# A change to a kernel

A Trainium2 kernel in raw Bass. Each change is traced through the code before it is run; then its result is given, and at the end why.

## The inputs

From the reference program:

~~~python
D_MODEL = 1024
BATCH = 1
SEQ = 512
DEPTH = 2
GRID_W = 64
CTX_LEN = 256
D_FF = 4 * D_MODEL
N_MOD = 6
MLA_HEADS = 8
QK_NOPE = 64
QK_ROPE = 32
QK_DIM = QK_NOPE + QK_ROPE
V_DIM = 64
MLA_WIDTH = MLA_HEADS * V_DIM
Q_LORA = 256
KV_LORA = 128
AXIS_DIM = QK_ROPE // 2
ROPE_THETA = 10000.0
Q_BLOCK = 128
SM_SCALE = 1.0 / math.sqrt(QK_DIM)
CONF_WIDTH = 256
CONF_K = 31
SC_WIDTH = 256
SC_K = 3
MIX_WIDTH = MLA_WIDTH + CONF_WIDTH + SC_WIDTH
Q_END = Q_LORA
KV_START = Q_END
KV_END = KV_START + KV_LORA
ROPE_END = KV_END + QK_ROPE
CONF_END = ROPE_END + 2 * CONF_WIDTH
IN_WIDTH = CONF_END + 3 * SC_WIDTH
EPS = 1e-6
DN_HEADS = 4
DN_DK = 128
DN_DV = 128
DN_CONV = 4
DN_CHUNK = 64
DN_WIDTH = DN_HEADS * DN_DV
POOL_WINDOWS = (2, 4, 8, 16)
POOL_GROUP = 128
POOL_WIDTH = POOL_GROUP * len(POOL_WINDOWS)
SA_HEADS = 4
SA_HEAD_DIM = 128
SA_WIDTH = SA_HEADS * SA_HEAD_DIM
IDX_HEADS = 4
IDX_DIM = 64
TOPK_MAX = 256
NORM_EPS = 1e-6
N_BRANCH = 3
BRANCH_WIDTH = 512
def setup_inputs(seed=0):
    out = dict(first_inputs(seed))
    for name, value in second_inputs(seed + 1).items():
        if name != "x":
            out[name + "_2"] = value
    return out
def setup_inputs(seed=0):
    import zlib
    import numpy as np
    out = dict(_drawn_inputs(seed))
    spreads = {}
    factors = {'g_q': 7.514,
     'conf_dw_b': 5.848,
     'conf_ln_g': 3.876,
     'conf_ln_b': 8.0,
     'norm_g_2': 3.262,
     'gate_b_2': 8.0,
     'dn_onorm_2': 8.0,
     'q_norm_2': 8.0,
     'k_norm_2': 8.0}
    for name, (base, spread) in spreads.items():
        noise = np.random.default_rng([zlib.crc32(name.encode()), seed]).standard_normal(out[name].shape)
        drawn = base * np.exp(spread * noise) if base else spread * noise
        out[name] = jnp.asarray(drawn.astype(out[name].dtype))
    for name, factor in factors.items():
        out[name] = (out[name] * factor).astype(out[name].dtype)
    return out
~~~

## The kernel

This version passes the check below. Parts that the changes do not touch are left out, as marked.

~~~python
import math
from contextlib import ExitStack
from itertools import chain
import numpy as np
import concourse.bass as bass
from concourse import mybir
L = 2
NH, QD = 8, 96
BIG = 1.0e30
SMALL = -3.0e38
MARK = -3.3e38
SM1 = 1.0 / math.sqrt(96.0)
# ... lines 13 to 27 left out
WN_ADD = ((("T3", 1), ("T4", 1)), (("T1", 1), ("T2", 1)), (("T4", 2),))
# ... lines 29 to 86 left out
        for h, at in enumerate((0, 512, 512)):
# ... lines 88 to 109 left out
    at, out = 0, {}
# ... lines 111 to 114 left out
CONSTS = [("ident", 128), ("r1c", 4 * 16), ("r1s", 4 * 16), ("ut", 128), ("ml", 128), ("mu", 128), ("lev", 7 * 128),
# ... lines 116 to 118 left out
    at, n = places(CONSTS)
# ... lines 120 to 153 left out
class Signal:
    def __init__(self, handle):
        self.h, self.n, self.at, self.total = handle, 0, {}, 0
    def up(self, *events):
        self.n += 1
        for e in events:
            self.at[e] = self.n
        return 1
    def landed(self, *events):
        self.n += 16
        for e in events:
            self.at[e] = self.n
        return 16
# ... lines 167 to 169 left out
    def wait_ge(self, sig, event):
        value = event if isinstance(event, int) else sig.at[event]
        if self.met.get(sig, 0) < value:
            self.met[sig] = value
            self.e.wait_ge(sig.h, value)
class Blank:
    def wait_ge(self, *a, **k):
        return self
    def then_inc(self, *a, **k):
        return self
# ... lines 180 to 182 left out
    def wait_ge(self, sig, event):
        return None
def run(steps):
    for _ in steps:
        pass
def weave(main, side, rate, late=0.0, finish=True):
# ... lines 189 to 203 left out
        for _ in range(at.count(n)):
# ... lines 205 to 208 left out
    for _ in range(n):
# ... lines 210 to 215 left out
    for _ in range(n):
# ... lines 217 to 220 left out
    for _ in range(n):
# ... lines 222 to 224 left out
class Ctx:
    def __init__(self, nc, stack, srcs):
        self.nc, self.stack, self.src = nc, stack, srcs
# ... lines 228 to 232 left out
        self.offs, at = [], 0
# ... lines 234 to 259 left out
        self.place, self.before, last, n = {}, {}, [None] * (2 * NS), 0
# ... lines 261 to 267 left out
    def fetches(self):
        at = {item: n for n, item in enumerate(self.order)}
        def free(item):
# ... lines 271 to 302 left out
        parts = [(kind, (*u, q) if kind == "m" else u) for kind, u in self.order if (kind, u) not in first and kind != "p"
# ... lines 304 to 317 left out
        at = self.offs[self.of[("wn", n, g, name)][0]]
# ... lines 319 to 324 left out
    def wn_full(self, n, name):
        f, half = {"11": (0, 0), "T3": (1, 0), "21": (1, 0), "T4": (1, 1), "T1": (0, 1), "T2": (0, 0), "22": (1, 0)}[name]
# ... lines 327 to 334 left out
        at = self.of[(key, n, h)].index(u) if key == "wo" and h == 0 else 4
        nt = 2 if n == "c0" else 4
# ... lines 337 to 349 left out
    def bank(self, key):
        return self.BK[self.where[key]]
    def pair(self, key):
        n = self.where[key]
        return self.PS[:, 512 * n:512 * n + 1024]
    def at(self, off, shape, dt=F32):
        self.names += 1
        return self.nc.alloc_sbuf_tensor_at(f"t{self.names}", shape, dt, offset=off)
    def row(self, off, shapes, dt=F32):
        out = []
        for shape in shapes:
            out.append(self.at(off, shape, dt))
            off += (4 * int(np.prod(shape[1:])) + 31) // 32 * 32
        return out, off
    def memory(self):
        C1, NC1 = places(COLS1)
        C2, NC2 = places(COLS2)
        R2, NR2 = places(ROWS2)
        CC, NCC = places(CONSTS)
        self.C1, self.C2, self.R2, self.CC = C1, C2, R2, CC
        self.PS = self.stack.enter_context(self.nc.psum_tensor("ps", [128, 4096], F32))
# ... lines 371 to 373 left out
        parts = [self.row(a + 16384 * n, [[128, 2, 512]] * 2)[0] for n in (0, 1)]
        (self.AH, self.AL), a = self.row(a, [[128, 8, 512]] * 2, F32R)
        self.RAW, a = self.row(a, [[128, 1024]] * NR)
# ... lines 377 to 384 stand in the diff
                [128, L, 2, 8, 2], [128, L, 2, 256], [128, 16]])
        one = a
# ... lines 387 to 390 left out
        more, _ = self.row(mix, [[128, 2, 512]] * 4)
# ... lines 392 to 394 left out
        (self.Z8, self.QTM, self.CV, self.S2), early = self.row(
            mix, [[128, 2048], [128, 4, 768], [128, 2, 512], [128, 2, 512]])
        (xn0, self.ZC, tm, self.U, self.H2), a = self.row(
            early, [[128, 512], [128, 256], [128, 1024], [128, 2, 542], [128, 2, 514]])
        (self.ZT,), a = self.row(a, [[128, 3, 512]])
        self.TP, _ = self.row(a, [[128, 4, 2, 8]] * 4)
        (self.J,), a = self.row(a, [[128, 256]])
        self.RT, a = self.row(a, [[128, 8, 2, 8]] * 4)
# ... lines 403 to 408 stand in the diff
        assert a <= self.top, (a, self.top)
        self.XN, self.TM = {"mix": xn0}, {"mix": tm}
        self.Y, self.ROW = {}, {}
        (self.Y["c0"], self.ROW["c0"]), _ = self.row(mix + 8192, [[128, 2, 1024], [128, 1024]])
        (x0, x1, tm), _ = self.row(one + 13056 + 4096, [[128, 512], [128, 512], [128, 1024]])
        self.XN["c1"], self.TM["c1"] = x0, tm
        (self.Y["l0"], self.ROW["l0"]), a = self.row(one, [[128, 4, 1024], [128, 1024]])
        assert a <= ring
        self.Y["l1"], self.ROW["l1"] = self.Y["l0"], self.ROW["l0"]
        self.BH, self.BL, self.R3 = {}, {}, {}
        for n, off, T in (("mc0", mix, 256), ("ml0", ring, 512), ("ml1", ring, 512)):
# ... lines 420 to 423 left out
            assert a <= self.top, (a, self.top)
        tail = two - 4 * sum(((int(np.prod(shape)) + 7) // 8 * 8 for shape in
                              ((NCC,), (L, NC2), (L, NR2), (16,), (64,), (64,), (L, 24)))) + 4 * self.CC["ut"][0]
# ... lines 427 to 432 stand in the diff
        (self.M, self.SZ, self.WI, self.BE, self.GG, self.GX, self.GC, self.EA, self.SM), a = self.row(
            two, [[128, 8, 512], [128, 4, 512]] + [[128, 4, 4]] * 5 + [[128, 4], [128, 4, 332]])
# ... lines 435 to 437 left out
        (self.XN["two"], self.TM["two"]), _ = self.row(a, [[128, 512], [128, 1024]])
        self.TQ, _ = self.row(a, [[128, 512]] * 2)
        (self.ST,), a = self.row(a, [[128, 4, 128]])
        self.D = []
        for _ in range(2):
# ... lines 443 to 445 left out
        late = a
# ... lines 447 to 467 left out
        nt = 2 if n[0] == "c" else 4
# ... lines 469 to 488 left out
def pe_program(P, c):
# ... lines 490 to 494 left out
    free, kept = {n: () for n in range(8)}, set()
# ... lines 496 to 499 left out
        free[n] = freed
    def bank(ring, key, *freed, held=False):
        n = next(n for n in ring if n not in kept)
        ring.remove(n)
        ring.append(n)
        if held:
            kept.add(n)
        opened(n, freed)
        c.where[key] = n
        return c.BK[n]
# ... lines 510 to 512 left out
    def pair(ring, key, *freed):
        n = next(n for n in ring if n % 2 == 0 and n + 1 in ring)
        for m in (n, n + 1):
            ring.remove(m)
            ring.append(m)
            opened(m, freed)
        c.where[key] = n
        return c.pair(key)
# ... lines 521 to 524 left out
    def product_gemm(stage, mode, parts, T, w, tiles, ready, freed, banks=(0, 1, 2, 3), bs=None):
        aH, aL = parts
        bs = bs or range(T // 128 if mode == "TM" else w // 128)
        for kh, u in enumerate(c.of[stage]):
# ... lines 529 to 587 left out
        x, nt, scale, shift, scratch, prev, read = prep_of(c, n)
        turns([B[:, 128 * t:128 * t + 128] for t in range(nt)], [x[:, t, 128 * k:128 * k + 128] for t in range(nt)],
              ("pt", n, k))
    def prep(n):
        x, nt, scale, shift, scratch, prev, read = prep_of(c, n)
        ks = prep_order(n)
# ... lines 594 to 600 stand in the diff
        turned_x(n, ks[2], bank(main, ("pt", n, ks[2]), (dve, ("pl", n, ks[2]))))
        yield 0
        B = bank(main, ("rb", n), (act, ("rb", n)))
        P.wait_ge(pool, ("rstd", n))
        for t in range(nt):
            m = p.matmul(B[:, 128 * t:128 * t + 128], c.st[:, 8 + t:9 + t].to_broadcast([128, 128]), ident,
# ... lines 607 to 648 left out
    def row_of(n, i, m, s, at=None):
        if at is None:
            Q = pair(main, ("row", n), (act, ("row", n)))
        else:
# ... lines 653 to 655 left out
            Q = c.pair(("row", n))
        P.wait_ge(pool, ("gp", i, m))
        for j in range(8):
            m_ = p.matmul(Q[:, 128 * j:128 * j + 128], c.GP[:, i, m, j, s:s + 1].to_broadcast([128, 128]), ident,
                          start=True, stop=True)
        m_.then_inc(product.h, product.up(("row", n)))
    def attention(n, nk, nt, tail):
        rope = n[0] == "l"
        heads = [6, 7]
        k0s = list(range(0, nk, 4))
# ... lines 666 to 672 stand in the diff
            turns([Q[0:96, 128 * t:128 * t + 128] for t in range(nt)],
                  [c.QTM[:, t, 96 * h:96 * h + 96] for t in range(nt)], ("qt", n, h))
            turns([Q[0:64, 512 + 128 * j:640 + 128 * j] for j in range(min(4, nk))],
                  [c.KTM[:, j, 64 * h:64 * h + 64] for j in range(min(4, nk))], ("kt", n, h, 0))
        def load_rest(h):
            done(("head", n, h))
            if h and nk <= 4:
                return
            Q = c.pair(("head", n, h))
# ... lines 682 to 687 left out
            if h == 0:
                for k0 in k0s:
                    c.where[("kr", n, k0)] = 4 + k0 // 4
                    opened(4 + k0 // 4, ((dve, ("ktr", n, "r", k0)),))
                    R = c.bank(("kr", n, k0))
                    turns([R[0:96, 128 * j:128 * j + 128] for j in range(min(4, nk - k0))],
                          [c.KTM[:, k0 + j, 448:544] for j in range(min(4, nk - k0))], ("kt", n, "r", k0))
        def logits(u):
            h, t = divmod(u, nt)
            b = h % 2
            nh = (nk + 1) // 2 * 128
            Q = pair([2 * (u % 3), 2 * (u % 3) + 1], ("u", n, u), (act, ("pT", n, u)),
# ... lines 700 to 707 stand in the diff
        def turn(u):
            Q = c.pair(("u", n, u))
            P.wait_ge(act, ("ex", n, u))
            turns([Q[:, 128 * j:128 * j + 128] for j in range(nk)],
                  [c.PP[u % 2][:, 128 * j:128 * j + 128] for j in range(nk)], ("pT", n, u))
        def valued(u):
            h, t = divmod(u, nt)
            Q = c.pair(("u", n, u))
# ... lines 716 to 755 left out
    def put(n, c0, t, ring):
        B = bank(ring, ("put", n, c0, t), (dve, ("ml", n, c0, t)))
        if c0:
            src = c.M1
            P.wait_ge(pool, ("m1", n, t))
            P.wait_ge(gemm, ("end", ("sb", n)))
        else:
            nt = 4 if n[0] == "l" else 2
            src = c.Z8[:, 512 * t:512 * t + 512]
# ... lines 765 to 779 left out
    def mix(n):
        nt = 2 if n[0] == "c" else 4
        T = 128 * nt
        t_off, nk = (0, 2) if n[0] == "c" else (2, 6)
        rope, short = n[0] == "l", n == "c1"
        z = c.latent(n)
        AT = (c.AH, c.AL)
# ... lines 787 to 805 left out
        if not short:
# ... lines 807 to 815 left out
            for t in range(nt):
                Q = pair(ring, ("q", n, t), (act, ("q", n, t)))
# ... lines 818 to 829 left out
        for t in range(nt):
            Q = pair(ring, ("kv", n, t), (act, ("k", n, t)), (dve, ("v", n, t)))
# ... lines 832 to 837 left out
    def heads(n):
        nt, nk = (2, 2) if n[0] == "c" else (4, 6)
        tail = conv_tail(n, nt, [6, 7])
# ... lines 841 to 843 left out
        nt = 2 if n[0] == "c" else 4
# ... lines 845 to 849 left out
        nt = 2 if n[0] == "c" else 4
# ... lines 851 to 854 left out
        i, nt = LAYER[n], 2 if n[1] == "c" else 4
# ... lines 856 to 920 left out
    def chunk(i, n, D, turn_of):
        cs = slice(128 * n, 128 * n + 128)
        qT, kT, vb = (c.F[j][:, :, cs] for j in range(3))
        kn, T, Lm, LT, AT, TT, X = D[0:7]
# ... lines 925 to 964 left out
        for s in range(1, 7):
            w = 1 << s
            def half(ap, h, odd):
# ... lines 968 to 1064 left out
        for _ in range(10):
# ... lines 1066 to 1093 left out
    def scores(i):
        for t in range(1, 4):
            nk, cs = 128 * (t + 1), slice(128 * t, 128 * t + 128)
            for h in range(4):
                B = bank(side, ("ds", i, t, h), (dve, ("acc", i, t, h)))
                P.wait_ge(act, ("ix", i, 2))
                half = slice(64 * (h % 2), 64 * (h % 2) + 64)
# ... lines 1101 to 1152 left out
    def small(i, bs, ready, *j):
        return product_gemm(("sm", i, *j), "TM", (c.AH, c.AL), 512, 332, 8, ready, lambda b: ((act, ("sm", i, b)),),
# ... lines 1155 to 1161 stand in the diff
        yield from beside(weave(small(i, (0, 1), pairs[0], 0), first, 1.0), only(second, 3), ((7, 8, 8), (6, 7, 8))[i])
        onward(second, 2)
# ... lines 1164 to 1207 left out
    keys = onward(mix("c1"), 8)
# ... lines 1209 to 1220 left out
    ahead = [prep_pair("d1", 0)]
# ... lines 1222 to 1234 left out
        for _ in range(late):
# ... lines 1236 to 1245 left out
def act_program(A, c):
    a = A.e
    loaded, inputs, gemm, turned, product = c.s["loaded"], c.s["inputs"], c.s["gemm"], c.s["turned"], c.s["product"]
    w_hi, act, dve, pool = c.s["w_hi"], c.s["act"], c.s["dve"], c.s["pool"]
    upto = [0]
    def cut(u, ahead=AHEAD):
        while upto[0] < len(c.cut) and c.spos[c.cut[upto[0]]] <= c.spos[u] + ahead:
# ... lines 1253 to 1256 left out
            if isinstance(w, tuple):
                A.wait_ge(c.s_sum[w[3]], ("sum", *w[1:4]))
                a.activation(c.hi(w), c.wn_from(w), ACT.Copy).then_inc(w_hi.h, w_hi.up(("cut", w)))
# ... lines 1260 to 1262 left out
            if c.units[w][0][0] == "wo" and w == c.of[c.units[w][0]][2] and c.units[w][0][2] == 0:
                n = c.units[w][0][1]
                A.wait_ge(turned, ("ob", n, NH * (2 if n == "c0" else 4) - 1))
            A.wait_ge(c.s_of(w), ("raw", w))
            a.activation(c.hi(w), c.raw(w), ACT.Copy).then_inc(w_hi.h, w_hi.up(("cut", w)))
    def product_gemm(stage, nb, tiles, take, bs=None):
        for kh, u in enumerate(c.of[stage]):
# ... lines 1270 to 1276 left out
    def mods(i, lo, hi):
        for g in range(lo, hi):
# ... lines 1279 to 1281 left out
            a.activation(c.MROW[g % 2][0:98, :], c.bank(("mod", i, g))[0:98, 0:128], ACT.Copy).then_inc(
                act.h, act.up(("mrow", i, g)))
            yield
    def norm_rows():
        for i in range(L):
            A.wait_ge(product, ("ln", i))
            a.activation(c.LN[:, i, :, :].rearrange("p a b -> p (a b)"), c.bank(("ln", i)), ACT.Copy).then_inc(
                act.h, act.up(("ln", i)))
    def squares(n):
# ... lines 1291 to 1297 stand in the diff
            if t:
                A.wait_ge(act, ("ss", n, t - 1))
            a.activation(junk[:, :], x[:, t, :], ACT.Square, accum_out=c.st[:, t:t + 1]).then_inc(
                act.h, act.up(("ss", n, t)))
            yield 0
    def half_squares(h, ts=range(4)):
        for t in ts:
# ... lines 1305 to 1307 left out
            a.activation(c.TM["two"][:, 0:512], c.X[:, t, 512 * h:512 * h + 512], ACT.Square,
                         accum_out=c.st[:, 4 * h + t:4 * h + t + 1]).then_inc(act.h, act.up(("ss", "d1", h, t)))
            yield 0
    def prep(n, squared=False):
        x, nt, scale, shift, scratch, prev, read = prep_of(c, n)
        T = 128 * nt
        def high(k):
# ... lines 1315 to 1318 left out
            if shift is None:
                a.activation(c.AH[:, k, 0:T], B, ACT.Copy).then_inc(act.h, act.up(("ph", n, k)))
# ... lines 1321 to 1328 left out
        a.activation(c.XN[scratch][:, 0:T], c.bank(("rb", n))[:, 0:T], ACT.Copy).then_inc(act.h, act.up(("rb", n)))
# ... lines 1330 to 1341 left out
    def squares_d0(ts):
        for t in ts:
# ... lines 1344 to 1346 left out
            a.activation(c.TM["ml1"][:, :], c.X[:, t, :], ACT.Square, accum_out=c.st[:, t:t + 1]).then_inc(
                act.h, act.up(("ss", "d0", t)))
            yield
    def prep_pair(n, j):
        cols = slice(256 * j, 256 * j + 256)
        def high(k):
            A.wait_ge(dve, ("pn", n, k, j))
            a.activation(c.AH[:, k, cols], c.bank(("pt", n, k, j))[:, 0:256], ACT.Copy).then_inc(
# ... lines 1355 to 1363 left out
        a.activation(c.XN[scratch][:, cols], c.bank(("rb", n, j))[:, 0:256], ACT.Copy).then_inc(
# ... lines 1365 to 1373 left out
    def row_of(n):
        if n[0] != "m":
            A.wait_ge(product, ("o", n, NH * (2 if n[0] == "c" else 4) - 1))
        A.wait_ge(product, ("row", n))
        a.activation(c.ROW[n][:, :], c.pair(("row", n)), ACT.Copy).then_inc(act.h, act.up(("row", n)))
    def attention(n, nk, nt, tail):
        def load_head(h):
            A.wait_ge(turned, ("qt", n, h))
            if h >= 2:
# ... lines 1383 to 1388 stand in the diff
            lg = c.pair(("u", n, u)).rearrange("p (a n) -> p a n", a=2)[:, :, 0:nh]
            A.wait_ge(dve, ("nm", n, u))
# ... lines 1391 to 1394 left out
        def turn(u):
# ... lines 1396 to 1400 left out
            a.activation(PT[:, 0:e], c.pair(("u", n, u))[:, 0:e], ACT.Copy).then_inc(act.h, act.up(("pT", n, u)))
        def finish(t):
            A.wait_ge(dve, ("o", n, (NH - 1) * nt + t))
# ... lines 1404 to 1409 left out
        A.wait_ge(turned, ("zT", n, 2))
        if n[0] == "l":
# ... lines 1412 to 1423 stand in the diff
                finish(u - 3 - n_u + nt)
# ... lines 1425 to 1428 left out
            if u % nt == 1 and u // nt + 1 < NH:
# ... lines 1430 to 1432 left out
    def put(n, c0, t):
        A.wait_ge(dve, ("pg", n, c0, t))
        a.activation(c.AH[:, c0:c0 + 4, 128 * t:128 * t + 128],
                     c.bank(("put", n, c0, t)).rearrange("p (c n) -> p c n", c=4), ACT.Copy).then_inc(
            act.h, act.up(("mh", n, c0, t)))
    def conv_tail(n, nt):
        for t in range(nt):
# ... lines 1440 to 1443 left out
            a.activation(c.M1[:, :], c.bank(("ct", n, t)), ACT.Copy).then_inc(act.h, act.up(("m1", n, t)))
# ... lines 1445 to 1462 left out
        i, nt = LAYER[n], 2 if n[0] == "c" else 4
# ... lines 1464 to 1541 left out
    def heads(n):
        nt, nk = (2, 2) if n[0] == "c" else (4, 6)
        tail = conv_tail(n, nt)
# ... lines 1545 to 1554 left out
    def mlp(n, ahead, rate, sums=iter(())):
        nt = 2 if n[1] == "c" else 4
# ... lines 1557 to 1596 left out
        def part(g, name):
# ... lines 1598 to 1783 left out
        for _ in range(10):
# ... lines 1785 to 1795 left out
    def tm(i, key, TM, b):
        A.wait_ge(dve, ("brx", i, 1, 1, 3))
        A.wait_ge(gemm, ((key, i), b))
        a.activation(TM[:, b, :], c.bank(((key, i), b)), ACT.Copy).then_inc(act.h, act.up(("tm", i, key, b)))
# ... lines 1800 to 1808 left out
    def sparse_in(i):
        def vv(b):
            A.wait_ge(gemm, (("vc", i), b))
            a.activation(c.VV[:, b, :], c.bank((("vc", i), b)), ACT.Copy).then_inc(act.h, act.up(("vv", i, b)))
# ... lines 1813 to 1818 left out
    def attend(i, t):
        nk = 128 * (t + 1)
        for hp in range(2):
# ... lines 1822 to 1829 left out
            for j in range(2):
# ... lines 1831 to 1833 left out
                a.activation(c.PT2[:, j, 0:nk], c.bank(("sp", q, j))[:, 0:nk], ACT.Copy).then_inc(
# ... lines 1835 to 1838 left out
    def gate_part(i):
        for h in range(2):
            yield from gates(i, 0, h)
            yield from branch(i, 0, h)
# ... lines 1843 to 1849 stand in the diff
        second = prep_pair(f"d{i}", 1)
        lead = weave(product_gemm(("sm", i, 0), 4, 8, sm, (0, 1)), first, 1.0)
# ... lines 1852 to 1872 left out
    A.wait_ge(c.s["ctx"], 16)
# ... lines 1874 to 1897 left out
    keys = onward(mix("c1"), 7)
# ... lines 1899 to 1916 left out
    ahead = [prep_pair("d1", 0)]
    run(layer(0, first))
    run(layer(1, ahead[0]))
def dve_program(V, c):
    v = V.e
    loaded, inputs, gemm, turned, product = c.s["loaded"], c.s["inputs"], c.s["gemm"], c.s["turned"], c.s["product"]
# ... lines 1923 to 1925 left out
        for kh in range(len(c.of[stage])):
# ... lines 1927 to 1946 left out
        x, nt, scale, shift, scratch, prev, read = prep_of(c, n)
# ... lines 1948 to 1981 left out
    def prep_pair(n, j):
        cols, s, r = slice(256 * j, 256 * j + 256), 2 * j, c.st[:, 8 + 2 * j:10 + 2 * j]
# ... lines 1984 to 1993 left out
        src = c.st[:, s:s + 2]
        if n == "d1":
# ... lines 1996 to 1998 left out
            src = r
# ... lines 2000 to 2014 left out
        nt = 2 if "c" in n else 4
        x, y = c.XC if "c" in n else c.X, c.Y[n]
        row = c.ROW[n][:, :] if n[0] == "m" else None
# ... lines 2018 to 2029 left out
        for _ in range(late):
# ... lines 2031 to 2071 left out
    def rotate(d1, d2, p1, p2, co, si, tmp, crossed, *events):
# ... lines 2073 to 2081 left out
        v.tensor_tensor(d1, tmp[0], tmp[1], ALU.subtract).then_inc(dve.h, dve.up())
        v.tensor_tensor(d2, tmp[2], tmp[3], ALU.add).then_inc(dve.h, dve.up(*events))
    def attention(n, nk, nt, tail):
        k0s = list(range(0, nk, 4))
        def load_head(h):
# ... lines 2087 to 2089 left out
            V.wait_ge(turned, ("kt", n, h, 0))
            v.tensor_copy(c.KT[h % 2][0:64, 0:w], c.pair(("head", n, h))[0:64, 512:512 + w]).then_inc(
                dve.h, dve.up(("ktr", n, h, 0), ("kt", n, h)))
        def load_rest(h):
            b, Q = h % 2, c.pair(("head", n, h))
            for k0 in k0s[1:]:
                w = 128 * (nk - k0)
                V.wait_ge(turned, ("kt", n, h, k0))
                v.tensor_copy(c.KT[b][0:64, 128 * k0:128 * k0 + w], Q[0:64, 0:w]).then_inc(
                    dve.h, dve.up(("ktr", n, h, k0), ("kt", n, h)))
            if h == 0:
# ... lines 2101 to 2110 stand in the diff
        def logits(u):
            nh = (nk + 1) // 2 * 128
            mx, nm = (c.st[:, 32 + 4 * (u % 3) + j:33 + 4 * (u % 3) + j] for j in (0, 1))
            lg = c.pair(("u", n, u)).rearrange("p (a n) -> p a n", a=2)[:, :, 0:nh]
# ... lines 2115 to 2118 left out
        def valued(u):
# ... lines 2120 to 2124 left out
            v.tensor_copy(c.turned_o(n)[m % 2], c.pair(("u", n, u))[:, 896:1024]).then_inc(
# ... lines 2126 to 2130 left out
        def back(u):
            h, t = divmod(u, nt)
            at, _ = share(u)
# ... lines 2134 to 2136 left out
            v.tensor_tensor(c.Z8[:, to:to + 128].rearrange("p (a n) -> p a n", a=2),
                            c.bank(("ob", n, u))[:, 0:128].rearrange("p (a n) -> p a n", a=2),
                            c.st[:, at:at + 2].unsqueeze(2).to_broadcast([128, 2, 64]), ALU.mult).then_inc(
                dve.h, dve.up(("o", n, u)))
        def finish(t):
            src = c.Z8[:, 512 * t:512 * t + 512]
            V.wait_ge(pool, ("ar", n, t))
            v.tensor_scalar(src, src, c.CST[:, t, 14:15], None, ALU.mult).then_inc(dve.h, dve.up(("at", n, t)))
        def turn(u):
# ... lines 2146 to 2149 left out
            v.reciprocal(c.st[:, ri:ri + 1], rs).then_inc(dve.h, dve.up(("ri", n, u)))
            if nk > 4:
# ... lines 2152 to 2155 left out
                v.tensor_copy(PT[:, 512:128 * nk], c.pair(("u", n, u))[:, 512:128 * nk]).then_inc(
# ... lines 2157 to 2184 left out
        nt = 2 if n[0] == "c" else 4
# ... lines 2186 to 2204 left out
    def mix(n):
        i, nt = LAYER[n], 2 if n[0] == "c" else 4
        T = 128 * nt
        t_off, nk = (0, 2) if n[0] == "c" else (2, 6)
        rope, short = n[0] == "l", n == "c1"
# ... lines 2210 to 2264 left out
        kr = z[:, :, 384:416]
# ... lines 2266 to 2292 left out
    def heads(n):
        nt, nk = (2, 2) if n[0] == "c" else (4, 6)
        tail = conv_tail(n, nt)
# ... lines 2296 to 2298 left out
        nt = 2 if n[0] == "c" else 4
# ... lines 2300 to 2307 left out
    def mlp(n, ahead, rate):
        nt = 2 if n[1] == "c" else 4
# ... lines 2310 to 2372 left out
        def took(g, name):
            Q = c.PS[:, 512 * c.where[("wn", n, g, name)]:512 * c.where[("wn", n, g, name)] + 1024]
            Q = Q.rearrange("p (b n) -> p b n", b=2)
# ... lines 2376 to 2440 left out
    def chunk(i, n, D, turn_of):
        cs = slice(128 * n, 128 * n + 128)
        qT, vb = c.F[0][:, :, cs], c.F[2][:, :, cs]
        kn, T, Lm, LT, AT, TT, X = (D[j][:, :, :] for j in range(7))
# ... lines 2445 to 2598 left out
    def pool_part(i):
        def windows():
            P = c.con("pc").rearrange("p (g n) -> p g n", g=4)
            V.wait_ge(pool, ("pad", i))
            for b in range(4):
                U = c.YT[:, b, :]
                src, w = U, 1
                V.wait_ge(act, ("ub", i, b))
                for m in range(b + 1):
# ... lines 2608 to 2611 left out
                    src, w = dst, 2 * w
# ... lines 2613 to 2688 left out
        for _ in range(10):
# ... lines 2690 to 2790 left out
    def gate_part(i):
        for h in range(2):
            yield from gates(i, 0, h)
            yield from branch(i, 0, h)
# ... lines 2795 to 2801 stand in the diff
            V.wait_ge(gemm, (("wout", i, s), b))
            v.scalar_tensor_tensor(xs, c.bank((("wout", i, s), b)), 0.5, xs, ALU.mult, ALU.add).then_inc(
# ... lines 2804 to 2825 left out
    for i in range(L):
        w = c.c1("conf_dw_w", i)
        v.tensor_scalar(w, w, 0.5, None, ALU.mult).then_inc(dve.h, dve.up(("half", "conf_dw_w", i)))
# ... lines 2829 to 2839 left out
        onward(steps, 4)
        run(mods(0, n, n + 1))
# ... lines 2842 to 2848 stand in the diff
    for i in range(L):
        v.tensor_scalar(c.hgb[:, i, :], c.c2("gate_b_2", i), 0.5, None, ALU.mult).then_inc(dve.h, dve.up("hgb"))
        for name in ("conv_w_2", "dn_onorm_2", "pool_scale_2"):
            w = c.c2(name, i)
            v.tensor_scalar(w, w, 0.5, None, ALU.mult).then_inc(dve.h, dve.up(("half", name, i)))
    run(mods(1, 1, 2))
    rest = onward(beside(heads("l0"), mods(1, 2, 5), (4, 5, 12)), 4 * NH + 2)
# ... lines 2856 to 2862 left out
    keys = onward(mix("c1"), 8)
# ... lines 2864 to 2877 left out
    ahead = [prep_pair("d1", 0)]
    run(layer(0, first, stream))
    run(layer(1, ahead[0]))
def pool_program(G, c):
    g = e = G.e
    loaded, inputs, gemm, turned, product = c.s["loaded"], c.s["inputs"], c.s["gemm"], c.s["turned"], c.s["product"]
    w_hi, w_lo, act, dve, pool = c.s["w_hi"], c.s["w_lo"], c.s["act"], c.s["dve"], c.s["pool"]
    upto = [0]
    def cut(u, ahead=AHEAD):
# ... lines 2887 to 2906 left out
        for kh, u in enumerate(c.of[stage]):
# ... lines 2908 to 2943 left out
        x, nt, scale, shift, scratch, prev, read = prep_of(c, n)
# ... lines 2945 to 2956 left out
        for _ in range(12):
# ... lines 2958 to 2965 left out
        nt = 2 if "c" in n else 4
# ... lines 2967 to 2972 left out
    def attention(n, nk, nt, tail):
        def finish(t):
# ... lines 2975 to 2982 stand in the diff
                cut(c.of[("wq", n)][1])
            if u == n_u + 1:
                cut(*c.of[("wkv", n)])
            next(tail, None)
            yield
    def conv_tail(n, nt):
        LN = c.LN[:, LAYER[n], :, :]
        for t in range(nt):
# ... lines 2991 to 2998 left out
            g.tensor_scalar(u, u, s[:, 6:7], s[:, 8:9], ALU.subtract, ALU.mult).then_inc(pool.h, pool.up())
# ... lines 3000 to 3016 left out
    def mix(n):
        nt = 2 if n[0] == "c" else 4
        T = 128 * nt
        rope, short = n[0] == "l", n == "c1"
# ... lines 3021 to 3059 left out
    def heads(n):
        nt, nk = (2, 2) if n[0] == "c" else (4, 6)
        tail = conv_tail(n, nt)
# ... lines 3063 to 3065 left out
        nt = 2 if n[0] == "c" else 4
        for h in range(2):
            yield from product_gemm(("wo", n, h), nt, 8, lambda b: None)
    def mlp(n, ahead, rate):
        nt = 2 if n[1] == "c" else 4
# ... lines 3071 to 3093 left out
        for gr in range(4):
# ... lines 3095 to 3104 left out
            if seven(n, gr):
                early = adds(gr + 1, WN_ADD[0]) if seven(n, gr + 1) else iter(())
# ... lines 3107 to 3116 left out
    def chunk(i, n, D, turn_of):
        kn, T, Lm, LT, AT, TT, X = (D[j][:, :, :] for j in range(7))
# ... lines 3119 to 3165 left out
    def to_branch(i, n, src, hi, lo):
        for k in range(4):
            G.wait_ge(dve, ("brh", i, n, k))
            g.tensor_tensor(lo[:, k, :], src[:, k, :], hi[:, k, :].bitcast(F32), ALU.subtract).then_inc(
# ... lines 3170 to 3207 left out
    def attend(i, t):
        for _ in range(9):
            yield
    def gate_part(i):
        for h in range(2):
            yield from gates(i, 0, h)
            yield from branch(i, 0, h)
# ... lines 3215 to 3221 stand in the diff
        yield from beside(main, stream, (1,)) if i == 0 else main
        onward(second, 2)
# ... lines 3224 to 3237 left out
    g.memset(c.half[:, :], -0.5).then_inc(pool.h, pool.up("half"))
# ... lines 3239 to 3246 left out
        onward(first, 4)
        run(mods(0, n, n + 1))
# ... lines 3249 to 3255 stand in the diff
    run(mods(1, 1, 2))
    rest = onward(beside(heads("l0"), mods(1, 2, 5), (4, 5, 12)), 4 * NH + 2)
# ... lines 3258 to 3264 left out
    keys = onward(mix("c1"), 8)
# ... lines 3266 to 3279 left out
    ahead = [prep_pair("d1", 0)]
    run(layer(0, first, onward(residual_pair(1), 1)))
    run(layer(1, ahead[0]))
def sp_program(S, c):
    s = S.e
    loaded, ctx, inputs = c.s["loaded"], c.s["ctx"], c.s["inputs"]
    gemm, turned, product, out = c.s["gemm"], c.s["turned"], c.s["product"], c.s["out"]
    w_hi, w_lo, dve, act, pool = c.s["w_hi"], c.s["w_lo"], c.s["dve"], c.s["act"], c.s["pool"]
    src = c.src
    def fetch(u):
# ... lines 3290 to 3296 left out
        s.dma_start(c.raw(u), src["wbig"][c.offs[u]:c.offs[u] + 128 * c.size[u]].rearrange(
            "(p n) -> p n", p=128)).then_inc(c.s_of(u).h, c.s_of(u).landed(("raw", u)))
# ... lines 3299 to 3307 left out
    def fetch_mod(i, g, qs=(0, 1, 2, 3)):
# ... lines 3309 to 3321 left out
        for q in qs:
            n = c.mod_slots(i, g)[q]
            m = 48 * i + 4 * g + q
            s.dma_start(c.RING[n][:, :, :].rearrange("p k n -> p (k n)"),
                        src["wmod"][131072 * m:131072 * m + 131072].rearrange("(p n) -> p n", p=128)).then_inc(
                c.s_mod[n].h, c.s_mod[n].landed((i, 4 * g + q)))
    s.dma_start(c.SCV[:, :, :], src["cv"]).then_inc(loaded.h, loaded.landed())
    s.dma_start(c.cols1[:, :, :], src["cols1"]).then_inc(loaded.h, loaded.landed())
    s.dma_start(c.K[:, 0:128], src["const"][:, 0:128]).then_inc(loaded.h, loaded.landed())
    s.dma_start(c.XC[:, :, :], src["ctx"]).then_inc(ctx.h, ctx.landed())
# ... lines 3332 to 3335 left out
    for kind, item in c.fetches():
# ... lines 3337 to 3341 left out
            fetch_mod(*item[0:2], item[2:])
        elif kind == "late":
# ... lines 3344 to 3353 stand in the diff
    to = src["out"].rearrange("b (t p) d -> p (b t) d", p=128)
    for h in range(2):
        for b in range(4):
            S.wait_ge(dve, ("x", "d1", h, b))
            s.dma_start(to[:, b, 512 * h:512 * h + 512], c.X[:, b, 512 * h:512 * h + 512]).then_inc(
                out.h, out.landed())
# ... lines 3360 to 3379 left out
def pack(inputs):
    a = {k: np.asarray(v) for k, v in inputs.items()}
    def unit(u):
        _, name, index, row, tiles, cols = u
# ... lines 3384 to 3392 left out
    def cols(parts, i):
# ... lines 3394 to 3401 left out
        "ctx": tiled(a["ctx"], 2),
# ... lines 3403 to 3421 left out
~~~

## The check

Each version is built for the chip and then run in the instruction-level simulator with its race detector on. The run must end, and the outputs must be finite and agree with the reference within bounds. A version can fail by a data race, a semaphore race, a deadlock, NaN or inf, wrong values, a read of memory that it has not written, or a refusal by the build. The simulator fills memory that was never written with NaN and refuses most reads of bytes that still belong to an earlier tile.

## Change 1, to the kernel above

~~~diff
--- before.py
+++ after.py
@@ -377,8 +377,8 @@
         self.WH, a = self.row(a, [[128, 1024]] * NS, F32R)
         self.WL, a = self.row(a, [[128, 1024]] * NS, F32R)
         self.WX = [self.row(a - 4096 * NS * w, [[128, 1024]] * NS)[0] for w in (2, 1)]
-        (self.K, self.cols2, self.rows2, self.half, self.st, self.st2, self.hgb), a = self.row(
-            a, [[128, NCC], [128, L, NC2], [128, L, NR2], [128, 16], [128, 64], [128, 64], [128, L, 24]])
+        (self.K, self.rows2, self.cols2, self.half, self.st, self.st2, self.hgb), a = self.row(
+            a, [[128, NCC], [128, L, NR2], [128, L, NC2], [128, 16], [128, 64], [128, 64], [128, L, 24]])
         two = a
         (self.XC, self.cols1, self.SCV, self.TH, self.MODS, self.SA1, self.GP, self.LN, self.rs), a = self.row(
             a, [[128, 2, 1024], [128, L, NC1], [128, 8, 2], [128, 8, 2], [128, L, 48, 2], [128, L, 2, 8, 2],
@@ -403,6 +403,8 @@
         assert a <= self.top, (a, self.top)
         self.KT, a = self.row(early, [[96, 768]] * 2)
         self.QT, a = self.row(a, [[96, 512]] * 2)
+        lows, _ = self.row(early, [[96, 768]] * 2 + [[96, 512]] * 2, F32R)
+        self.KTL, self.QTL = lows[0:2], lows[2:4]
         self.PP, a = self.row(a, [[128, 768]] * 2)
         self.PT, a = self.row(a, [[128, 768]] * 2)
         (self.M1, self.M2, self.CST), a = self.row(a, [[128, 512], [128, 256], [128, 4, 16]])
@@ -427,6 +429,9 @@
         w, a = self.row(one, [[128, 2, 1024]] * 3)
         assert a <= ring
         w += self.row(tail, [[128, 2, 1024]])[0]
+        highs, a = self.row(tail, [[96, 768]] * 2 + [[96, 512]] * 2, F32R)
+        assert a <= tail + 4 * (NCC - self.CC["ut"][0]) + 4 * L * NR2
+        self.KTH, self.QTH = highs[0:2], highs[2:4]
         self.WN = dict(zip(WN_SUM, w))
         self.WNL = dict(zip(WN_SUM, self.row(one, [[128, 2, 1024]] * 3, F32R)[0] + self.row(tail, [[128, 2, 1024]], F32R)[0]))
         self.HF, _ = self.row(self.top - 16384, [[128, 4, 512]] * 2)
@@ -594,7 +599,7 @@
         if prev:
             P.wait_ge(dve, ("x", "d0", 1, nt - 1) if n == "d1" else ("x", prev, nt - 1))
         else:
-            P.wait_ge(*((c.s["ctx"], 16) if n == "c0" else (c.s["inputs"], 64)))
+            P.wait_ge(*((c.s["ctx"], 16) if n == "c0" else (c.s["inputs"], 48)))
         for k in ks[0:2]:
             turned_x(n, k, bank(main, ("pt", n, k), (dve, ("pl", n, k))))
         yield 0
@@ -666,7 +671,7 @@
         def load_head(h):
             Q = pair(heads, ("head", n, h))
             at = c.where[("head", n, h)]
-            free[at], free[at + 1] = ((act, ("qt", n, h)),), ((dve, ("ktr", n, h, 0)),)
+            free[at], free[at + 1] = ((act, ("qh" if rope else "qt", n, h)),), ((dve, ("ktr", n, h, 0)),)
             kept.add(at)
             if h >= 2:
                 P.wait_ge(dve, ("kt", n, h - 1))
@@ -700,8 +705,17 @@
                      *([(dve, ("pT", n, u))] if nk > 4 else []), *([(dve, ("oc", n, u))] if h % 2 else []))
             P.wait_ge(act, ("qt", n, h))
             P.wait_ge(dve, ("kt", n, h))
+            if rope:
+                P.wait_ge(pool, ("ql", n, h))
+                P.wait_ge(pool, ("kl", n, h))
             for j in range(2):
                 k0, kn = j * nh, min(nh, nk * 128 - j * nh)
+                if rope:
+                    parts = (c.QTH, c.KTH), (c.QTH, c.KTL), (c.QTL, c.KTH)
+                    for m_, (q, k) in enumerate(parts):
+                        m = p.matmul(Q[:, 512 * j:512 * j + kn], q[b][:, 128 * t:128 * t + 128], k[b][:, k0:k0 + kn],
+                                     start=m_ == 0, stop=m_ == 2)
+                    continue
                 m = p.matmul(Q[:, 512 * j:512 * j + kn], c.QT[b][:, 128 * t:128 * t + 128], c.KT[b][:, k0:k0 + kn],
                              start=True, stop=True)
             m.then_inc(product.h, product.up(("lg", n, u)))
@@ -1155,7 +1169,7 @@
                             bs=bs)
     def layer(i, first):
         if i == 0:
-            P.wait_ge(c.s["late"], 16)
+            P.wait_ge(c.s["late"], 32)
         n = f"d{i}"
         pairs = [lambda k, j=j: ((act, ("ph", n, k, j)), (dve, ("pl", n, k, j))) for j in range(2)]
         second = prep_pair(n, 1)
@@ -1291,7 +1305,7 @@
         x, nt, scale, shift, scratch, prev, read = prep_of(c, n)
         junk = c.TM["c1" if n == "l1" else scratch]
         if n == "l0":
-            A.wait_ge(inputs, 64)
+            A.wait_ge(inputs, 48)
         for t in range(nt):
             if prev:
                 A.wait_ge(dve, ("x", prev, t))
@@ -1383,6 +1397,14 @@
                 A.wait_ge(product, ("lg", n, nt * (h - 1) - 1))
             a.activation(c.QT[h % 2][:, 0:128 * nt], c.pair(("head", n, h))[0:96, 0:128 * nt], ACT.Copy).then_inc(
                 act.h, act.up(("qt", n, h)))
+            if n[0] == "l":
+                a.activation(c.QTH[h % 2][:, 0:128 * nt], c.pair(("head", n, h))[0:96, 0:128 * nt], ACT.Copy).then_inc(
+                    act.h, act.up(("qh", n, h)))
+        def keys(h, part):
+            rows, cols = 64 if h > 1 else 96, slice(512, 768) if part else slice(0, 512)
+            A.wait_ge(dve, ("kt", n, h) if part or not h else ("ktr", n, h, 0))
+            a.activation(c.KTH[h % 2][0:rows, cols], c.KT[h % 2][0:rows, cols], ACT.Copy).then_inc(
+                act.h, act.up(("kh", n, h, part)))
         def logits(u):
             nh = (nk + 1) // 2 * 128
             nm, rs = (c.st[:, 32 + 4 * (u % 3) + j:33 + 4 * (u % 3) + j] for j in (1, 2))
@@ -1412,12 +1434,20 @@
             A.wait_ge(dve, ("qr", n, nt - 1))
         A.wait_ge(gemm, ("end", ("sb", n)))
         load_head(0)
+        if n[0] == "l":
+            keys(0, 0)
+            keys(0, 1)
         n_u = NH * nt
         for u in range(n_u + 5):
+            ahead = u // nt + 1 if n[0] == "l" and u // nt + 1 < NH else None
+            if ahead and u % nt == 3:
+                keys(ahead, 1)
             if u < n_u:
                 logits(u)
             if 1 <= u <= n_u:
                 turn(u - 1)
+            if ahead and u % nt == 2:
+                keys(ahead, 0)
             if u >= n_u - nt + 5:
                 put(n, 0, u - 5 - n_u + nt)
             if n_u - nt + 3 <= u < n_u + 3:
@@ -1843,7 +1873,7 @@
         yield from gates(i, 2, 0)
     def layer(i, first):
         if i == 0:
-            A.wait_ge(c.s["late"], 16)
+            A.wait_ge(c.s["late"], 32)
         def sm(b):
             A.wait_ge(gemm, (sm_stage(i, b), b))
             a.activation(c.SM[:, b, :], c.bank((sm_stage(i, b), b))[:, 0:332], ACT.Copy).then_inc(act.h, act.up(("sm", i, b)))
@@ -2101,10 +2131,11 @@
                 for k0 in k0s:
                     kn = min(4, nk - k0)
                     V.wait_ge(turned, ("kt", n, "r", k0))
-                    v.tensor_copy(c.KT[0][64:96, 128 * k0:128 * (k0 + kn)],
-                                  c.bank(("kr", n, k0))[64:96, 0:128 * kn]).then_inc(
-                        dve.h, dve.up(("ktr", n, "r", k0), ("kt", n, h)))
-            if h == 1:
+                    for K in c.KT if n[0] == "l" else c.KT[0:1]:
+                        v.tensor_copy(K[64:96, 128 * k0:128 * (k0 + kn)],
+                                      c.bank(("kr", n, k0))[64:96, 0:128 * kn]).then_inc(
+                            dve.h, dve.up(("ktr", n, "r", k0), ("kt", n, h)))
+            if h == 1 and n[0] == "c":
                 V.wait_ge(dve, ("ktr", n, "r", k0s[-1]))
                 v.tensor_copy(c.KT[1][64:96, 0:128 * nk], c.KT[0][64:96, 0:128 * nk]).then_inc(
                     dve.h, dve.up(("kt", n, h)))
@@ -2795,7 +2826,7 @@
         yield from gates(i, 2, 0)
     def layer(i, first, stream=iter(())):
         if i == 0:
-            V.wait_ge(c.s["late"], 16)
+            V.wait_ge(c.s["late"], 32)
         def out(s, b):
             h = min(s, 1)
             xs = c.X[:, b, 512 * h:512 * h + 512]
@@ -2842,7 +2873,7 @@
     run(steps)
     rest = onward(weave(heads("c0"), mods(0, 5, 12), 0.45, -1.0), 2 * NH + 2)
     next(rest)
-    V.wait_ge(inputs, 64)
+    V.wait_ge(inputs, 48)
     g = prep("l0")
     run(beside(weave(project("c0"), both(rest, g, 4), 1.0), only(g, 3), (11, 14, 15)))
     run(beside(weave(mix("l0"), chain(g, residual("c0", 1)), 0.6), mods(1, 0, 1), (56,)))
@@ -2975,8 +3006,28 @@
             r = c.CST[:, t, 14:15]
             G.wait_ge(act, ("as", n, t))
             rstd(r, c.CST[:, t, 13:14], 1.0 / 512, ("ar", n, t))
+        def queries(h):
+            G.wait_ge(act, ("qh", n, h))
+            g.tensor_tensor(c.QTL[h % 2][:, :], c.QT[h % 2][:, :], c.QTH[h % 2][:, :].bitcast(F32), ALU.subtract).then_inc(
+                pool.h, pool.up(("ql", n, h)))
+        def keys(h, part):
+            rows, cols = 64 if h > 1 else 96, slice(512, 768) if part else slice(0, 512)
+            G.wait_ge(act, ("kh", n, h, part))
+            g.tensor_tensor(c.KTL[h % 2][0:rows, cols], c.KT[h % 2][0:rows, cols],
+                            c.KTH[h % 2][0:rows, cols].bitcast(F32), ALU.subtract).then_inc(
+                pool.h, pool.up(("kl", n, h)))
+        if n[0] == "l":
+            queries(0)
+            keys(0, 0)
+            keys(0, 1)
         n_u = NH * nt
         for u in range(n_u + 5):
+            ahead = u // nt + 1 if n[0] == "l" and u // nt + 1 < NH else None
+            if ahead and u % nt == 2:
+                queries(ahead)
+                keys(ahead, 0)
+            if ahead and u % nt == 3:
+                keys(ahead, 1)
             if n_u - nt + 3 <= u < n_u + 3:
                 finish(u - 3 - n_u + nt)
             if u == n_u:
@@ -3215,7 +3266,7 @@
         yield from gates(i, 2, 0)
     def layer(i, first, stream=iter(())):
         if i == 0:
-            G.wait_ge(c.s["late"], 16)
+            G.wait_ge(c.s["late"], 32)
         second = prep_pair(f"d{i}", 1)
         main = beside(weave(product_gemm(("sm", i, 0), 4, 8, lambda b: None, (0, 1)), first, 1.0), only(second, 3),
                       ((6, 7, 7), (5, 6, 7))[i])
@@ -3249,7 +3300,7 @@
     run(first)
     rest = onward(weave(heads("c0"), mods(0, 5, 12), 0.45, -1.0), 2 * NH + 2)
     next(rest)
-    G.wait_ge(inputs, 64)
+    G.wait_ge(inputs, 48)
     steps = prep("l0")
     run(beside(weave(project("c0"), both(rest, steps, 4), 1.0), only(steps, 3), (11, 14, 15)))
     run(beside(weave(mix("l0"), then(steps, residual, "c0"), 0.6), mods(1, 0, 1), (56,)))
@@ -3344,10 +3395,10 @@
             S.wait_ge(gemm, ("w", ("wn", "ml1", 2, "T2", 1)))
             s.dma_start(c.K[:, c.CC["ut"][0]:], src["const"][:, c.CC["ut"][0]:]).then_inc(
                 c.s["late"].h, c.s["late"].landed())
+            s.dma_start(c.rows2[:, :, :], src["rows2"]).then_inc(c.s["late"].h, c.s["late"].landed())
         elif kind == "const":
             s.dma_start(c.K[:, 128:c.CC["ut"][0]], src["const"][:, 128:c.CC["ut"][0]]).then_inc(inputs.h, inputs.landed())
             s.dma_start(c.cols2[:, :, :], src["cols2"]).then_inc(inputs.h, inputs.landed())
-            s.dma_start(c.rows2[:, :, :], src["rows2"]).then_inc(inputs.h, inputs.landed())
         else:
             S.wait_ge(product, ("mod", 0, 8))
             s.dma_start(c.X[:, :, :], src["x"]).then_inc(inputs.h, inputs.landed())
~~~

### Trace

1. The diff, in order.
 - Memory: `rows2` and `cols2` swap places after `K`.
 - `KTL`/`QTL` are F32R names at `early`. `KTH`/`QTH` are F32R at `tail`, with an assert.
 - PE: `prep` waits for inputs 48 instead of 64. In `load_head`, the bank release becomes `"qh"` for rope. `logits` gets pool waits and three products per half. `layer` waits for late 32.
 - ACT: inputs 48; a second copy into `QTH`; new `keys`, called before and inside the loop; late 32.
 - DVE: at head 0 the rope rows go into both `KT` buffers for "l"; the head 1 copy stays only for "c"; late 32, inputs 48.
 - Pool: new `queries` and `keys`; late 32, inputs 48.
 - SP: the `rows2` DMA moves from `inputs` to `late`.

2. Addresses. `lows` uses the same base and shapes as `KT`, `QT`, with 3072, 3072, 2048, 2048 bytes per partition. So `KTL[b]` is `KT[b]` and `QTL[b]` is `QT[b]`: the subtract runs in place. `highs` takes 10240 bytes from `tail`. `tail` is the address of `K` column `ut`: the sum of block sizes does not depend on order, so swapping `rows2` and `cols2` leaves it right. The assert bounds the block by the end of `rows2`, so `cols2`, loaded early, is not touched. `NCC` and `NR2` are not fully printed; the assert's value cannot be formed.

3. Semaphore counts. `inputs` had four DMAs: const, cols2, rows2, x, giving 64. With rows2 gone, 48 is the total. All four compute engines' printed waits change to 48. `late` now gets 16 + 16 = 32, and all four `layer` waits are 32. Does a wait below the total exist on a semaphore shared by two DMAs in flight? The Trainium skill (DMA: Bandwidth & Descriptors) warns that an intermediate value can be met by mixed increments; 32 and 48 are full totals, so neither can pass early. Other waits on `inputs` in left-out lines cannot be judged.

4. Is `rows2` read before layer 0? The `hgb` and `half` work reads `c.c2`, that is `cols2`, which is still on `inputs`. No printed line reads `rows2` early. The rows2 DMA follows `S.wait_ge(gemm, ("w", ("wn", "ml1", 2, "T2", 1)))` on the same queue. That gemm event follows every `lg` matmul of l1 on PE, and PE had waited for ACT and pool before those. The Trainium skill (TensorE) states that matmuls start and complete in program order. So the DMA cannot overtake a reader of `KTH` or `QTH`.

5. `tail` also holds the fourth `WN`. Do pool's sums for a later MLP overwrite `KTH` while l0's logits run? Pool's `finish(3)` of attention waits `("as", n, 3)`. ACT's `finish` waits for dve `("o", n, 31)`, which follows the output of unit 31, itself after `lg` 31. Sums placed after that are ordered. The MLP's start lines are left out, but the `mc0` buffers start at `mix`, where `Z8` lives, so that MLP belongs after the attention. In the other direction, l1's `QTH` write waits for `turned ("qt", "l1", 0)` and `gemm ("end", ("sb", n))`, which PE issues after ml0.

6. Q path, head 0. PE transposes into `Q[0:96, ...]`. ACT copies to `QT[0]` (`"qt"`), then to `QTH[0]` (`"qh"`), both out of PSUM. Pool waits `"qh"`, a later count on the same semaphore, then writes `QT - QTH` over `QT`. ACT does not read `QT`, so pool's in-place write has no ACT reader. PE waits `"ql"`. Head 2 reuses buffer 0: ACT waits `("lg", n, nt*(2-1)-1)` = lg 3, the last unit of head 0. Head 7 waits lg 23, the last of head 5. Both `QT` and `QTH` are covered.

7. PSUM release: ACT now reads the bank twice. `free[at]` becomes `("qh", ...)` for rope, so an `opened` of that bank waits for the second read. For "c", `"qt"` is the only read and remains. `load_rest` writes k0 = 4 keys into the first bank; lines 682 to 687 are left out, so which wait precedes that write is not seen. The printed `free[at]` entry is what `opened` consumes elsewhere, and it carries the new event.

8. K path, head 0. DVE writes rows 0:64 of `KT[0]`, columns 0:512 and then 512:768, then rows 64:96 of both buffers for k0 = 0 and 4. The last of these holds `("kt", n, 0)`. ACT `keys(0,0)` and `keys(0,1)` wait for it and read 96 rows; pool subtracts after `"kh"`. Head 1, part 0, waits only `("ktr", n, 1, 0)`: are rows 64:96 of `KT[1]` there? They were counted earlier on the single dve semaphore, so yes. Part 1 waits `("kt", n, 1)`, now set by `load_rest(1)`'s copy of 512:768. This closes.

9. Heads 2 to 7 process rows 0:64 only. Rows 64:96 of `KTH` and `KTL` keep head 0's and head 1's split through head 7, and nobody writes `KTH`'s until l1's head 0. The removed head 1 copy would have read an already overwritten `KT[0]`; for "l" it no longer runs, since both buffers are filled from PSUM. Part 0 reads columns 0:512 while `load_rest` may write 512:768: disjoint.

10. DVE now writes `KT[1]` rows 64:96 earlier, at early+3072 to +6143, inside the mix scratch `tm` (+3072 to +7167). DVE waits `turned ("kt", n, "r", k0)`, which PE issues after c0's logits and after head 0's Q and K inputs exist. `QT[0]` already overlaps `tm` from +6144 at this same time. No live reader shows.

11. Deadlock. ACT loads head h+1 at the end of u%4 = 1, runs `keys(.,0)` after `turn` at u%4 = 2, and `keys(.,1)` before `logits` at u%4 = 3. At u = 3 it needs DVE's `load_rest(1)`, hence PE's transposes. PE needs them before `logits(4)`; its earlier work up to `turn(2)` needs `ex` 2, already issued by ACT. Pool at u = 2 and 3 waits for exactly those ACT steps, and PE needs pool first at u = 4. At u = 27 and 31 the same holds: ahead = 7 at 27, none at 31. No cycle shows; the exact PE and DVE placement is left out.

12. Legality and values. Both matmul operands are F32R, written as F32R by ACT and pool. `kn` is 384, within one bank for each j; `start` only on the first product, `stop` on the third, and j = 0, 1 use different banks. hi·hi + hi·lo + lo·hi omits only lo·lo. Pool touches SBUF alone; the Trainium skill (GPSIMD) gives each core its own 16 partitions, and the in-place subtract stays in its partition. `m` after the loop is the last product of j = 1, so `lg` is signalled last.

13. Weighing. No certain fault was found. The riskiest access is pool's in-place subtract over `KT`, which ACT must have read first; `G.wait_ge(act, ("kh", n, h, part))` closes it. Remaining doubts are the bank rewrite in the unseen `load_rest` lines and unseen waits on `inputs`. The forecast is a pass.

Verdict before the run: it passes the check (chance of passing: 83 in 100).

### Result

The version passed the check. It also gave the right result on a Trainium2 chip.

## Why change 1 passed

A near version deadlocked:

~~~text
DeadlockException: Deadlock detected!
simulate(): machine quiescent with 5 timeline(s) still parked — deadlock:
  Core 0: PE is stuck at I-1353 (EventSemaphore, just before kernel.py:528): s_inputs (Sem102) is 48 and must be >= 64. Everything found on this core that adds to it has run; SP I-28815 (DMACopy, kernel.py:3404) is the last in program order.
  Core 0: PL is stuck at I-26123 (EventSemaphore, just before kernel.py:2936): s_w_hi (Sem107) is 20 and must be >= 21. ACT I-17151 (Activation, kernel.py:1281) would add 1, but comes 1 instruction after I-17150, where ACT is stuck; 479 more instructions would add to it.
[cut]
~~~

From that version to this one:

~~~diff
--- before.py
+++ after.py
@@ -600,5 +600,5 @@
             P.wait_ge(dve, ("x", "d0", 1, nt - 1) if n == "d1" else ("x", prev, nt - 1))
         else:
-            P.wait_ge(*((c.s["ctx"], 16) if n == "c0" else (c.s["inputs"], 64)))
+            P.wait_ge(*((c.s["ctx"], 16) if n == "c0" else (c.s["inputs"], 48)))
         for k in ks[0:2]:
             turned_x(n, k, bank(main, ("pt", n, k), (dve, ("pl", n, k))))
~~~

The change takes one DMA off `inputs`: the `rows2` transfer now does `c.s["late"].landed()`. Each `landed` adds 16, so the three transfers left on `inputs` (const, `cols2`, `x`) end at 48. The easiest break was a wait still asking for the old total. PE's `prep` wait, now `(c.s["inputs"], 48)`, is the line that keeps it right; ACT's `squares`, DVE and Pool ask for 48 as well, and the four `layer` waits ask for 32 on `late`, which now has two transfers.

The near version differs only in that PE line, left at 64. Its message says `s_inputs (Sem102) is 48 and must be >= 64` and that everything adding to it has run, with PE stuck there. Pool's park on `s_w_hi` at 20 of 21 needs an ACT instruction one place behind ACT's own stuck one; likely this follows from PE's stop, since the cut message does not show ACT's wait.

The deciding rule, from the code and confirmed by the message: a wait above the sum of all increments never ends.

The in-place split is ordered too: ACT's `"qh"` and `"kh"` precede Pool's subtract, and PE waits for `"ql"` and `"kl"`.

The trace in hindsight. The forecast was right. Step 3 decided it: three transfers give 48 and two give 32, matching every printed wait, the PE one included. Recounted, `lows` and `highs` each take 3072 + 3072 + 2048 + 2048 = 10240 bytes, and head 7 does wait for `lg` 23.

No step that carries the forecast is false. Step 9 overstates one point: the fourth `WN` shares `tail` with `KTH`, as step 5 says, so an MLP between the two attentions can write those rows. This does no harm, because l1's heads 0 and 1 split all 96 rows again.

Steps 2, 3, 5, 7, 10 and 11 left points to unprinted lines: the size assert, other waits on `inputs`, the start of the MLP, `load_rest`'s bank reuse, the scratch readers and the placement of PE and DVE work. The build and the simulator pass settle these for the simulator: the assert held, and no race or deadlock was found. The chip run is reported separately, with the right result.

To carry over. When a DMA moves from one counted semaphore to another, recount both totals at 16 per transfer and match every wait on either semaphore, engine by engine: one wait left at the old total on the semaphore that lost the transfer parks that engine for ever.
